# A change to a kernel

A Trainium2 kernel in raw Bass. Each change is traced through the code before it is run; then its result is given, and at the end why.

## The inputs

From the reference program:

~~~python
D_MODEL = 1024
BATCH = 1
SEQ = 512
DEPTH = 2
N_MIXERS = 2
N_CONV_LAYERS = (DEPTH + 1) // 2
N_ATTN_LAYERS = DEPTH // 2
CONV_WIDTH = 3
N_HEADS = 16
HEAD_DIM = D_MODEL // N_HEADS
GRID_W = 64
WIN_H_MAX = 8
WIN_W = 16
D_FF = 4 * D_MODEL
NORM_EPS = 1e-6
kernel_name = "hybrid_shortconv_natten2d_encoder"
_drawn_inputs = setup_inputs
def setup_inputs(seed: int = 0) -> dict:
    key = jax.random.key(seed)
    ks = jax.random.split(key, 16)
    d = D_MODEL
    f32 = jnp.float32
    nrm = lambda k, shp, s: jax.random.normal(k, shp, f32) * s
    return {
        "x": nrm(ks[0], (BATCH, SEQ, d), 1.0),
        "norm_mix": 1.0 + nrm(ks[1], (DEPTH, d), 0.05),
        "conv_w_in": nrm(ks[2], (N_CONV_LAYERS, d, 3 * d), d ** -0.5),
        "conv_w": nrm(ks[3], (N_CONV_LAYERS, CONV_WIDTH, d), CONV_WIDTH ** -0.5),
        "conv_w_out": nrm(ks[4], (N_CONV_LAYERS, d, d), d ** -0.5),
        "attn_w_qkv": nrm(ks[5], (N_ATTN_LAYERS, d, 3 * d), d ** -0.5),
        "attn_rpb": nrm(ks[6], (N_ATTN_LAYERS, N_HEADS, 2 * WIN_H_MAX - 1, 2 * WIN_W - 1), 0.5),
        "attn_w_o": nrm(ks[7], (N_ATTN_LAYERS, d, d), d ** -0.5),
        "norm_mlp": 1.0 + nrm(ks[8], (DEPTH, d), 0.05),
        "mlp_w_up": nrm(ks[9], (DEPTH, d, D_FF), d ** -0.5),
        "mlp_w_down": nrm(ks[10], (DEPTH, D_FF, d), D_FF ** -0.5),
        "norm_final": 1.0 + nrm(ks[11], (d,), 0.05),
    }
def setup_inputs(seed=0):
    import zlib
    import numpy as np
    out = dict(_drawn_inputs(seed))
    spreads = {}
    factors = {}
    for name, (base, spread) in spreads.items():
        noise = np.random.default_rng([zlib.crc32(name.encode()), seed]).standard_normal(out[name].shape)
        drawn = base * np.exp(spread * noise) if base else spread * noise
        out[name] = __import__('jax').numpy.asarray(drawn.astype(out[name].dtype))
    for name, factor in factors.items():
        out[name] = (out[name] * factor).astype(out[name].dtype)
    return out
~~~

## The kernel

This version passes the check below. Parts that the changes do not touch are left out, as marked.

~~~python
import concourse.bass as bass
from concourse import mybir
from contextlib import ExitStack
P = 128
D = 1024
SEQ = 512
KT = D // P
HEADS = 16
HD = D // HEADS
ROWS, GW, WIN = 8, 64, 16
CHUNKS = 4
EPS = 1e-6
MLP_UNITS = 22 + 28 * (CHUNKS - 1)
W_CV = 0
W_B = 16
W_OUT = 24
W_MLP0 = 38
W_V = W_MLP0 + MLP_UNITS
W_QK = W_V + 14
W_WO = W_QK + 16
W_MLP1 = W_WO + 14
W_END = W_MLP1 + MLP_UNITS
SLOTS = 4
X_SLOTS = 4
NORMAL = ("P1", "P2", "P6", "P5", "P7", "P3", "P4")
# ... lines 26 to 33 stand in the diff
N_SECOND = 1 + 2 * CHUNKS
ENDS = (0, CHUNKS, 2 * CHUNKS)
STARTS = (0, 1, CHUNKS + 1)
BY_UNIT = (0, 1, CHUNKS + 1)
FIRST_BANK = {"P1": 0, "P6": 0, "P7": 0, "P4": 0, "P5": 2, "P3": 2, "P2": 4}
UP_BANK = {"P1": 6, "P6": 6, "P7": 6, "P4": 6, "P5": 2, "P3": 2, "P2": 0}
X_SLOT_OF = {"P1": 0, "P2": 1, "P6": 2, "P5": 3}
TARGET = {"P1": (0, 0), "P2": (0, 0), "P6": (0, 1), "P5": (1, 1), "P7": (1, 1), "P3": (0, 1), "P4": (1, 0)}
# ... lines 42 to 60 left out
Y_ROLES = ("Y11", "Y12", "Y21", "Y22")
# ... lines 62 to 104 left out
def qk_unit(j, i):
    return W_QK + 2 * j + i if j else W_V + 4 + i
# ... lines 107 to 136 left out
def encoder(nc, x, x_tok, wave, weights, blocks, sevens, small, gains, rpb, out):
# ... lines 138 to 140 left out
    with ctx:
        def sb(name, shape, dt=f32):
            return ctx.enter_context(nc.sbuf_tensor(name, shape, dt))
        def sem(name):
            return ctx.enter_context(nc.semaphore(name))
        xs = sb("xs", [P, 4, D])
        a_h = sb("a_h", [P, KT, SEQ], f32r)
        a_l = sb("a_l", [P, KT, SEQ], f32r)
        with nc.sbuf_tensor("raw", [P, 6 * D], f32) as raw_all:
            pass
# ... lines 151 to 156 stand in the diff
        gb = sb("gb", [P, D])
        ones = sb("ones", [P, P])
        ident = sb("ident", [P, P])
# ... lines 160 to 165 left out
        def stage(k):
            return raw_all[:, 4 * P * k:4 * P * (k + 1)].rearrange("p (s n) -> p s n", s=4)
# ... lines 168 to 172 left out
        S1 = big[:, 4096:5120].rearrange("p (k t) -> p k t", k=4)
        S2 = big[:, 5120:6144].rearrange("p (k t) -> p k t", k=4)
# ... lines 175 to 177 left out
        def block4(ap):
            return ap.rearrange("p (k t) -> p k t", k=4)
# ... lines 180 to 197 left out
        masked = big[:, 4096:4096 + 2 * BIAS_W]
        sqx = xs.rearrange("p t (a n) -> p (t a) n", a=2)
        xn = [big[:, 4096:5120], big[:, 5120:6144], big[:, 0:1024], big[:, 1024:2048]]
        v_tile = [big[:, 6144 + D * t:6144 + D * (t + 1)] for t in range(4)]
        v_shift = [big[:, 10240 + D * s:10240 + D * (s + 1)] for s in range(4)]
        V_AT = [(v_tile[0], v_tile[1]), (v_shift[0], v_shift[1]), (v_shift[1], v_shift[2]),
                (v_shift[2], v_shift[3])]
        q_h, q_l, k_h, k_l = (sx[:, 4096 + 512 * i:4608 + 512 * i] for i in range(4))
        prob = [big[:, 15360 + PROB_W * n:15360 + PROB_W * (n + 1)] for n in range(2)]
        probT = [big[:, 4096 + D * n:4096 + D * (n + 1)] for n in range(2)]
        head_bias = [big[:, 2 * BIAS_W * n:2 * BIAS_W * (n + 1)].rearrange("p (h k) -> p h k", h=2) for n in range(2)]
        BIAS_AT = [0, 8 * 24, 8 * 24, 8 * 55]
        h_h = hx[:, 0:4096].rearrange("p (k t) -> p k t", k=KT)
        h_l = hx[:, 4096:8192].rearrange("p (k t) -> p k t", k=KT)
# ... lines 212 to 220 stand in the diff
            return (a_l if low else a_h)[:, k:k + 4, t:t + 256]
        def v_part(name, low):
            if name in ("P1", "P2", "P4"):
                return x_quarter({"P1": "X11", "P2": "X12", "P4": "X22"}[name], low)
            at = 2 * D * {"P5": 0, "P6": 1, "P7": 2, "P3": 3}[name] + D * low
            return block4(hx[:, at:at + D])
        def v_out(half, f):
            return big[:, 6144 + 2048 * half:8192 + 2048 * half].rearrange("p (t n) -> p t n", t=2)[:, :, 512 * f:512 * f + 512]
        def s_part(name, low):
            k, t = {"S1": (0, 0), "S2": (4, 0), "S4": (0, 256)}[name]
            return (a_l if low else a_h)[:, k:k + 4, t:t + 256]
        def wo_part(name, low):
            if name in ("P5", "P6", "P3"):
                return s_part({"P5": "S1", "P6": "S2", "P3": "S4"}[name], low)
# ... lines 235 to 245 left out
        def up_pair(name):
            return block4(banks[:, 512 * UP_BANK[name]:512 * UP_BANK[name] + 1024])
        score, tposed, attn_out = [bank[2:4], [bank[1], bank[7]]], bank[4:6], bank[6]
        attn_last = bank[7]
        sums, spread = bank[7][:, 0:4], bank[6]
# ... lines 251 to 256 stand in the diff
            return banks[:, b:b + 1024].rearrange("p (t n) -> p t n", t=2)
        def q_bank(j):
            return 0 if j else 2
# ... lines 260 to 272 left out
        t_dram = [nc.dram_tensor(f"t_sums{i}", [4, P, 2 * D + 16], f32, kind="Internal").ap()[:, :, 0:2 * D] for i in range(2)]
# ... lines 274 to 278 left out
        gb_in = sem("gb_in")
        y_first = {role: sem(f"{role}_first") for role in Y_ROLES}
# ... lines 281 to 287 stand in the diff
        bias_in = [sem(f"bias_in{n}") for n in range(2)]
        stored = sem("stored")
# ... lines 290 to 302 left out
        taken = sem("taken")
# ... lines 304 to 335 left out
        tr_done = sem("tr_done")
# ... lines 337 to 341 left out
        banks_zero = sem("banks_zero")
# ... lines 343 to 357 left out
        s3_hi = sem("s3_hi")
        s3_lo = sem("s3_lo")
# ... lines 360 to 366 stand in the diff
        t_made = [sem(f"t_made{i}") for i in range(2)]
        v_copy = sem("v_copy")
        v_add = sem("v_add")
        v_sum = sem("v_sum")
        v_hi = sem("v_hi")
        v_lo = sem("v_lo")
# ... lines 373 to 377 left out
        def loaded(q, role):
            return (y_in[role], 16 * q) if q else (y_first[role], 16)
        def source(w):
# ... lines 381 to 386 left out
            role, there, count = {"P1": ("Y11", *loaded(q, "Y11")), "P2": ("Y21", *loaded(q, "Y21")),
# ... lines 388 to 405 left out
        def _(sp):
            sp.dma_start(par[:], small).then_inc(par_in, 16)
            for k in range(KT):
                sp.dma_start(xT[:, k, :], x[k]).then_inc(x_in[k], 16)
                if k:
                    sp.dma_start(raw_all[:, 4 * P * k:4 * P * (k + 1)], wave[k]).then_inc(first_in[k], 16)
# ... lines 412 to 419 left out
            def load_ring(first, last):
                for r in range(first, last):
                    sp.wait_ge(w_split, UNIT_OF_RING[r - 4] + 1)
                    if UNIT_OF_RING[r] in (W_V, W_WO):
                        sp.wait_ge(t_made[0 if UNIT_OF_RING[r] == W_V else 1], 16 * 4)
                    sp.dma_start(raw_all[:, D * (r % 4):D * (r % 4 + 1)], ring_source(r)).then_inc(raw_in[r % 4], 16)
# ... lines 426 to 429 left out
            def load_matrix(q, roles=LOAD_ORDER):
                before = {at: role for role, at in ROOMS[q - 1].items()}
                for role in roles:
                    was = before[ROOMS[q][role]]
                    if q == SEQ_ATTN:
                        sp.wait_ge(pv_done, 2 * KT)
                        sp.wait_ge(s_lo["S4"], 2)
# ... lines 437 to 445 left out
                    sp.dma_start(room[ROOMS[q][role]], blocks[q, Y_ROLES.index(role)]).then_inc(y_in[role], 16)
# ... lines 447 to 470 left out
        def _(pool):
            def add_sums(q):
                at = ROOMS[q]
                pool.wait_ge(t_sum, 2 * q + 2)
                pool.wait_ge(w_split, part_end(q, "P1"))
                pool.dma_start(room[at["Y11"]], room[at["T2"]], accum_op=ALU.add).then_inc(t3_in, 16)
                pool.wait_ge(w_split, part_end(q, "P2"))
                pool.dma_start(room[at["Y21"]], room[at["T2"]], accum_op=ALU.add).then_inc(t4_in, 16)
            def load_bias(j):
                if j > 1:
                    pool.wait_ge(s_free, 2 * (j - 1))
                pool.dma_start(head_bias[j % 2], bias_dram[:, 2 * j:2 * j + 2, :]).then_inc(bias_in[j % 2], 16)
# ... lines 483 to 495 left out
                pool.dma_start(bias_dram[:, 2 * j:2 * j + 2, :], masked.rearrange("p (h k) -> p h k", h=2)
                               ).then_inc(masked_out, 16)
# ... lines 498 to 503 stand in the diff
                for blk in (0, 1, 3):
                    col = WIN * blk + c
                    start = min(max(col - WIN // 2, 0), GW - WIN)
                    at, first = start - KEYS[blk][0], start - col + WIN - 1
# ... lines 508 to 557 stand in the diff
            last = N_SECOND - 1
            pool.wait_ge(gb_in, 16)
            pool.wait_ge(xb_lo, 7 * by_block(last) + 7)
            for t in range(2):
                pool.wait_ge(adds, adds_after(last, "P2") - 1 + t)
                pool.tensor_tensor(xg[t][:, 0:512], xs[:, t, 0:512], gb[:, 0:512], ALU.mult).then_inc(xg_ready, 1)
            pool.wait_ge(adds, adds_after(last, "P3"))
# ... lines 565 to 571 left out
        def _(pe):
# ... lines 573 to 576 left out
            def unit(w, b, half=None, ready=None, ks=range(KT)):
                wh, wl = first_form(wh_all, w), first_form(wl_all, w)
                cols = slice(0, SEQ) if half is None else slice(256 * half, 256 * half + 256)
                pe.wait_ge(w_split, w + 1)
                for k in ks:
                    if ready is not None:
                        pe.wait_ge(a_ready, ready + max(k + 1, 2))
                    last = three(bank[b][:, cols], wh[:, k, :], wl[:, k, :], a_h[:, k, cols], a_l[:, k, cols],
                                 k == 0, k == KT - 1, half is not None)
                if half != 0 and KT - 1 in ks:
                    last.then_inc(unit_done, 1)
            def transposes(n, half):
                for t in range(2):
                    pe.wait_ge(xn_odd if t else xn_even, 2 * (n - 1) + half + 1)
                    for k in range(KT):
# ... lines 592 to 594 left out
                        if t and k % 2:
                            last.then_inc(tr_done, 1)
            def second(tc):
                order = order_of(tc)
                for pos, name in enumerate(order):
# ... lines 600 to 619 left out
                    if name == "P4":
                        pe.wait_ge(adds, adds_after(tc, "P3" if tc in ENDS else "P7"))
# ... lines 622 to 652 left out
            def up_seven(n, c):
# ... lines 654 to 656 left out
                for pos, name in enumerate(order):
# ... lines 658 to 664 left out
                    if name in IN_ORDER:
                        pe.wait_ge(in_lo, 4 * n + IN_ORDER.index(name) + 1)
# ... lines 667 to 703 left out
            def v_blocks(name, ks):
                xh, xl = v_part(name, False), v_part(name, True)
                for k in ks:
                    w = W_V + V_UNIT[name] + k // 2
                    wh, wl = second_form(wh_all, w), second_form(wl_all, w)
                    pe.wait_ge(w_split, w + 1)
                    for t in range(2):
                        last = three(bank[V_BANK[name] + t][:], xh[:, k, P * t:P * t + P], xl[:, k, P * t:P * t + P],
                                     wh[:, k % 2, :], wl[:, k % 2, :], k == 0 and name in ("P1", "P2", "P4", "P5"), k == 3, True)
                    if k % 2:
                        last.then_inc(unit_done, 1)
# ... lines 715 to 720 stand in the diff
                for n, b in enumerate(HALVES[half]):
                    c0, nk = KEYS[b]
                    keys = slice(ROWS * c0, ROWS * (c0 + nk))
                    for q, k in ((q_h, k_h), (q_h, k_l), (q_l, k_h)):
                        for par_ in range(2):
                            rows = slice(HD * par_, HD * par_ + HD)
# ... lines 727 to 729 left out
            def prob_transposes(half, j):
                if j == 0:
                    pe.wait_ge(banks_zero, 2)
# ... lines 733 to 735 left out
                for par_ in range(2):
                    for n, b in enumerate(HALVES[half]):
                        at = prob_at(half, par_, n).start
                        for c, (_, width) in enumerate(CHUNKS_OF[b]):
                            t = 2 * n + c
                            last = nc.tensor.transpose(tposed[par_][0:width, P * t:P * t + P],
                                                       prob[half][:, at + P * c:at + P * c + width], ident[:])
                last.then_inc(t_done, 1)
            def values(half, j):
                pe.wait_ge(pt_ready, 2 * j + (half + 1))
                pe.wait_ge(pt_ready_o, 2 * j + (half + 1))
                if half == 0:
                    if j <= 4:
                        pe.wait_ge(hh_hi, j)
# ... lines 750 to 756 stand in the diff
                            rows = slice(HD * par_, HD * par_ + HD)
                            feats = slice(P * j + HD * par_, P * j + HD * par_ + HD)
# ... lines 759 to 811 left out
            for w in range(5, W_OUT):
                if w < 20:
                    pe.wait_ge(taken, w - 3)
                else:
                    pe.wait_ge(h_ready, w - 19)
                unit(w, w % 4)
# ... lines 818 to 820 left out
            v_blocks("P1", range(4))
            pe.wait_ge(a_ready, a_place(2, 0) + KT)
            v_blocks("P2", range(2))
            transposes(2, 1)
            v_blocks("P2", range(2, 4))
# ... lines 826 to 852 stand in the diff
                prob_transposes(1, j)
                values(0, j)
# ... lines 855 to 878 left out
            pe.wait_ge(s_lo["S2"], 2)
            o_blocks("P6", range(4))
            pe.wait_ge(s_lo["S1"], 2)
# ... lines 882 to 886 left out
            pe.wait_ge(s_lo["S4"], 2)
# ... lines 888 to 897 left out
        def _(act):
            def hi(w):
# ... lines 900 to 904 left out
                nc.scalar.activation(wh_all[:, w % SLOTS, :], src, ACT.Copy).then_inc(w_hi, 1)
            def x_first(tc, m):
# ... lines 907 to 909 left out
                nc.scalar.activation(x_part(tc, m // 4, False)[:, m % 4, :], hraw[:, m, 0:256], ACT.Copy).then_inc(x_hi, 1)
            def x_sums(tc, k):
# ... lines 912 to 914 left out
                nc.scalar.activation(x_part(tc, pos_of(tc, "P6"), False)[:, k, :], S2[:, k, :], ACT.Copy).then_inc(x_hi, 1)
                nc.scalar.activation(x_part(tc, pos_of(tc, "P5"), False)[:, k, :], S1[:, k, :], ACT.Copy).then_inc(x_hi, 1)
            def x_rest(tc, pos):
# ... lines 918 to 920 left out
                nc.scalar.activation(x_part(tc, pos, False), src, ACT.Copy).then_inc(x_hi, 1)
# ... lines 922 to 930 left out
            def normalised(n, t):
                act.wait_ge(rms_ready, 2 * (n - 1) + t // 2 + 1)
                nc.scalar.activation(xn[t], xs[:, t, :], ACT.Copy, scale=nrm[:, 5, t:t + 1]).then_inc(xn_even, 1)
# ... lines 934 to 938 left out
            def last_result(t):
                act.wait_ge(xw_ready, t + 1)
                act.wait_ge(rms_ready, 8 + t)
                nc.scalar.activation(xn[2 + t][:, 512:D], xw[t], ACT.Copy, scale=nrm[:, 5, 2 + t:3 + t]).then_inc(out_act, 1)
            def a_round(n, half):
                at = slice(256 * half, 256 * half + 256)
                for k in range(KT):
                    act.wait_ge(tr_done, 8 * (n - 1) + 4 * half + k // 2 + 1)
                    src = bank[norm_banks(n, half)[k // 2]][:, 256 * (k % 2):256 * (k % 2) + 256]
                    nc.scalar.activation(a_h[:, k, at], src, ACT.Copy, scale=gain(n, k)).then_inc(a_hi, 1)
            def x_block(tc, name):
                pos = pos_of(tc, name)
                if name in ("P5", "P6", "P7", "P3"):
                    act.wait_ge(sb_ready, 4 * by_block(tc) + {"P5": 1, "P7": 2, "P6": 3, "P3": 4}[name])
                else:
                    act.wait_ge(xb_ready, 4 * by_block(tc) + {"P4": 1, "P1": 2, "P2": 4}[name])
                if name != "P4" and pos >= 3:
                    act.wait_ge(unit_done, product_end(tc, pos - 3))
                nc.scalar.activation(x_part(tc, pos, False), block_source(tc, pos), ACT.Copy).then_inc(xb_hi, 1)
            def in_round(n, i):
                act.wait_ge(in_sum, 4 * n + i + 1)
                act.wait_ge(t_stored, 16 * 2)
                nc.scalar.activation(u_part(IN_ORDER[i], False), sum_raw[(1, 0, 1, 0)[i]], ACT.Copy).then_inc(in_hi, 1)
# ... lines 962 to 965 left out
            def up_seven(n, c):
                tb, tc = 3 * n + c - 1, 1 + CHUNKS * n + c
                first = MATRIX[7 * n + 2 * c][0]
                for pos in range(7):
# ... lines 970 to 974 left out
                    if pos == 0:
                        nc.scalar.activation(X_BLOCK["X22"], up_pair("P1"), ACT.Copy).then_inc(up_copy, 1)
# ... lines 977 to 980 left out
                    elif pos == 2:
                        nc.scalar.activation(X_BLOCK["X21"], up_pair("P6"), ACT.Copy).then_inc(up_copy, 1)
                    elif pos == 3:
                        nc.scalar.activation(X_BLOCK["X11"], up_pair("P5"), ACT.Copy).then_inc(up_copy, 1)
# ... lines 985 to 991 left out
                        act.wait_ge(c_sum, 3 * tb + 3)
                        relu_square(tb, 2, X_BLOCK["X21"], X_BLOCK["X21"])
# ... lines 994 to 1002 stand in the diff
                for pos in range(7 if n is None else 5):
                    for u in range(2):
# ... lines 1005 to 1012 stand in the diff
                        if pos < 2:
                            x_rest(tc, pos + 4)
# ... lines 1015 to 1021 left out
                act.wait_ge(adds, adds_after(tc, "P3"))
# ... lines 1023 to 1028 left out
                else:
                    act.wait_ge(xg_ready, 3)
                    act.wait_ge(rms_ready, 7)
                    nc.scalar.activation(xn[1], xg[1], ACT.Copy, scale=nrm[:, 5, 1:2]).then_inc(out_act, 1)
# ... lines 1033 to 1039 left out
                for t in range(2):
                    act.wait_ge(adds, adds_after(tc, "P7") + t + 1)
                    squares(n, 2 + t, 0)
                    if n == 4:
                        last_root(t)
                        if t == 0:
                            act.wait_ge(xg_ready, 4)
                            nc.scalar.activation(xn[0], xg[0], ACT.Copy, scale=nrm[:, 5, 0:1]).then_inc(out_act, 1)
# ... lines 1048 to 1059 left out
            def mlp(n):
                tc = 1 + CHUNKS * n
                for m in range(KT):
# ... lines 1063 to 1065 left out
                    hi(w + 4)
                    act.wait_ge(relu_done, 8 * n + m + 1)
                    nc.scalar.activation(hraw[:, m, :], hraw[:, m, :], ACT.Square).then_inc(h_ready, 1)
# ... lines 1069 to 1076 stand in the diff
                for c in range(1, CHUNKS):
                    up_seven(n, c)
                    second(tc + c)
            act.dma_start(raw_all[:, 0:4 * P], wave[0]).then_inc(first_in[0], 16)
            act.wait_ge(const_ready, 1)
            nc.scalar.activation(tok[:, 4, :], ones[:, 0:4], ACT.Copy)
            act.wait_ge(first_in[0], 16)
            nc.scalar.activation(wave_h[:, :, 0, :], stage(0), ACT.Copy).then_inc(piece_hi, 1)
            act.wait_ge(par_in, 16)
            for k in range(KT):
                act.wait_ge(x_in[k], 16)
                nc.scalar.activation(a_h[:, k, :], xT[:, k, :], ACT.Copy, scale=gain(0, k)).then_inc(a_hi, 1)
                if k:
                    act.wait_ge(first_in[k], 16)
                    nc.scalar.activation(wave_h[:, :, k, :], stage(k), ACT.Copy).then_inc(piece_hi if k < 4 else w_hi, 1)
# ... lines 1092 to 1094 left out
            nc.scalar.activation(wh_all[:, 0, 0:512], raw_all[:, 0:512], ACT.Copy).then_inc(half_hi, 1)
            act.wait_ge(var_ready, 1)
            nc.scalar.activation(tok[:, 1, :], tok[:, 0, :], ACT.Sqrt).then_inc(std_ready, 1)
            act.wait_ge(unit_done, 1)
# ... lines 1099 to 1111 stand in the diff
                act.wait_ge(unit_done, qk_unit(j, 0) + 1)
                nc.scalar.activation(q_h, bank[q_bank(j)][:], ACT.Copy, scale=HD ** -0.5).then_inc(qk_hi, 1)
            def round_k(j):
                act.wait_ge(unit_done, qk_unit(j, 1) + 1)
                nc.scalar.activation(k_h, bank[k_bank(j)][:], ACT.Copy).then_inc(qk_hi, 1)
            def v_got(name, half, f):
                act.wait_ge(unit_done, W_V + V_UNIT[name] + 2)
# ... lines 1119 to 1125 stand in the diff
            hi(W_V + 6)
            hi(W_V + 7)
            v_round(0)
# ... lines 1129 to 1146 left out
            for j in range(KT):
# ... lines 1148 to 1156 left out
                def evacuate(half):
                    act.wait_ge(t_done, 2 * j + (half + 1))
                    nc.scalar.activation(probT[half][:, 0:512], tposed[0][:], ACT.Copy).then_inc(pt_ready, 1)
                def s3_round(k):
                    act.wait_ge(s3_ready, k + 1)
                    nc.scalar.activation(h_h[:, k, 0:256], s3_room[:, k, :], ACT.Copy).then_inc(s3_hi, 1)
                def s_round(name, ks):
                    nc.scalar.activation(s_part(name, False)[:, ks, :], s_raw[name][:, ks, :], ACT.Copy).then_inc(s_hi[name], 1)
# ... lines 1165 to 1170 left out
                hi(W_QK + 2 * j + 6)
# ... lines 1172 to 1174 left out
                round_k(j + 1)
                evacuate(1)
# ... lines 1177 to 1182 stand in the diff
                    nc.scalar.activation(h_h[:, j, :], attn_out[:], ACT.Copy).then_inc(hh_hi, 1)
            hi(W_WO + 4)
            act.wait_ge(attn_free, 3)
            act.wait_ge(unit_done, W_WO)
            s_round("S2", slice(0, 3))
            evacuate(0)
            hi(W_WO + 5)
            s_round("S1", slice(0, 3))
            s_round("S4", slice(0, 3))
# ... lines 1192 to 1195 left out
            nc.scalar.activation(h_h[:, KT - 1, 0:256], attn_out[:, 0:256], ACT.Copy).then_inc(hh_hi, 1)
# ... lines 1197 to 1201 left out
            nc.scalar.activation(h_h[:, KT - 1, 256:512], attn_last[:, 256:512], ACT.Copy).then_inc(hh_hi, 1)
# ... lines 1203 to 1227 left out
        def _(dve):
# ... lines 1229 to 1233 left out
            def lo(w):
# ... lines 1235 to 1239 left out
                nc.vector.tensor_tensor(wl_all[:, s, :], src, wh_all[:, s, :].bitcast(f32), ALU.subtract).then_inc(w_split, 1)
            def rest(tc, pos, ks, src, count):
                dve.wait_ge(x_hi, 19 * by_unit(tc) + count)
                nc.vector.tensor_tensor(x_part(tc, pos, True)[:, ks, :], src,
                                        x_part(tc, pos, False)[:, ks, :].bitcast(f32), ALU.subtract).then_inc(x_lo, 1)
# ... lines 1245 to 1251 left out
            def sums_of_x(tc, m):
# ... lines 1253 to 1256 left out
                nc.vector.tensor_tensor(S1[:, k, :], hraw[:, k, right], hraw[:, m, right], ALU.add).then_inc(chain, 1)
# ... lines 1258 to 1260 left out
                nc.vector.tensor_tensor(S2[:, k, :], hraw[:, k, left], S1[:, k, :], ALU.subtract).then_inc(chain, 1)
                nc.vector.tensor_tensor(hraw[:, k, right], hraw[:, k, right], hraw[:, k, left], ALU.subtract)
                dve.wait_ge(chain, steps[0])
                nc.vector.tensor_tensor(hraw[:, m, left], hraw[:, m, left], S2[:, k, :], ALU.add).then_inc(s_ready, 1)
# ... lines 1265 to 1269 left out
            def sums_of_y(q, i):
                at = ROOMS[q]
                if i == 0:
                    dve.wait_ge(*loaded(q, "Y12"))
                    dve.wait_ge(*loaded(q, "Y11"))
                    nc.vector.tensor_tensor(room[at["Y12"]], room[at["Y12"]], room[at["Y11"]], ALU.subtract).then_inc(t_sum, 1)
                else:
                    dve.wait_ge(*loaded(q, "Y22"))
                    if q:
                        dve.wait_ge(w_split, part_end(q - 1, "P4" if q in (1, SEQ_ATTN) else "P3"))
                    dve.wait_ge(t_sum, 2 * q + 1)
                    nc.vector.tensor_tensor(room[at["T2"]], room[at["Y12"]], room[at["Y22"]], ALU.subtract).then_inc(t_sum, 1)
# ... lines 1282 to 1284 left out
            def in_sums(n, i):
# ... lines 1286 to 1291 left out
                    link(nc.vector.tensor_tensor(t0, t0, u_part("P1", False).bitcast(f32), ALU.subtract))
                elif i == 2:
                    nc.vector.tensor_tensor(t0, t0, u_part("P1", True).bitcast(f32), ALU.subtract).then_inc(in_sum, 1)
# ... lines 1295 to 1297 left out
                elif i == 4:
                    nc.vector.tensor_tensor(t1, t0, t1, ALU.subtract).then_inc(in_sum, 1)
# ... lines 1300 to 1304 left out
            def in_rest(n, i):
                dve.wait_ge(in_hi, 4 * n + i + 1)
                nc.vector.tensor_tensor(u_part(IN_ORDER[i], True), sum_raw[(1, 0, 1, 0)[i]],
                                        u_part(IN_ORDER[i], False).bitcast(f32), ALU.subtract).then_inc(in_lo, 1)
# ... lines 1309 to 1312 left out
            def x_block(tc, name):
                pos = pos_of(tc, name)
                dve.wait_ge(xb_hi, 7 * by_block(tc) + block_count(tc, name))
                nc.vector.tensor_tensor(x_part(tc, pos, True), block_source(tc, pos), x_part(tc, pos, False).bitcast(f32),
                                        ALU.subtract).then_inc(xb_lo, 1)
            def s_block(tc, i):
# ... lines 1319 to 1323 left out
                elif i == 1:
                    nc.vector.tensor_tensor(x21, x21, x11, ALU.subtract).then_inc(sb_ready, 1)
                elif i == 2:
                    dve.wait_ge(sb_ready, 4 * tb + 1)
                    nc.vector.tensor_tensor(x11, x11, x22, ALU.subtract).then_inc(sb_ready, 1)
# ... lines 1329 to 1359 left out
            def add(index, t, f, b):
                if index > 1:
                    dve.wait_ge(adds, index - 1)
# ... lines 1363 to 1416 left out
            def a_rest(n, half):
                at = slice(256 * half, 256 * half + 256)
                for k in range(KT):
                    dve.wait_ge(a_hi, a_place(n, half) + (k | 1) + 1)
                    src = bank[norm_banks(n, half)[k // 2]][:, 256 * (k % 2):256 * (k % 2) + 256]
                    nc.vector.scalar_tensor_tensor(out=a_l[:, k, at], in0=src, scalar=gain(n, k),
                                                   in1=a_h[:, k, at].bitcast(f32), op0=ALU.mult,
                                                   op1=ALU.subtract).then_inc(a_ready, 1)
# ... lines 1425 to 1514 left out
            def scaled(w, b, dst):
                dve.wait_ge(unit_done, w + 1)
                nc.vector.tensor_tensor(dst, bank[b][:], rstd, ALU.mult).then_inc(taken, 1)
# ... lines 1518 to 1526 left out
            for k in range(KT):
                dve.wait_ge(a_hi, k + 1)
                nc.vector.scalar_tensor_tensor(out=a_l[:, k, :], in0=xT[:, k, :], scalar=gain(0, k),
                                               in1=a_h[:, k, :].bitcast(f32), op0=ALU.mult,
                                               op1=ALU.subtract).then_inc(a_ready, 1)
# ... lines 1532 to 1558 left out
            nc.vector.tensor_tensor(wl_all[:, 0, 512:1024], raw_all[:, 512:1024], wh_all[:, 0, 512:1024].bitcast(f32),
                                    ALU.subtract).then_inc(w_split, 1)
# ... lines 1561 to 1564 left out
            for m in range(KT):
# ... lines 1566 to 1576 left out
                dve.wait_ge(taken, w + 2)
# ... lines 1578 to 1603 left out
            def soft_scores(half, j):
                done = 2 * j + (half + 1)
                dve.wait_ge(s_done, done)
                dve.wait_ge(bias_in[j % 2], 16 * (j // 2 + 1))
                nc.vector.memset(stat[:, half, 2, :], 0.0)
                for par_ in range(2):
                    for n, b in enumerate(HALVES[half]):
                        q = 2 * par_ + n
                        last = nc.vector.tensor_tensor_reduce(
                            out=prob[half][:, prob_at(half, par_, n)], in0=score[half][par_][:, score_at(half, n)],
                            in1=head_bias[j % 2][:, par_, BIAS_AT[b]:BIAS_AT[b] + ROWS * KEYS[b][1]],
                            scale=1.0, scalar=-3e38, op0=ALU.add, op1=ALU.max,
                            accum_out=stat[:, half, 0, q:q + 1])
                last.then_inc(s_free, 1)
                dve.wait_ge(s_free, done)
                nc.vector.tensor_scalar(stat[:, half, 1, :], stat[:, half, 0, :], -1.0, None,
                                        ALU.mult).then_inc(neg_ready, 1)
            def normalise(half, j):
                done = 2 * j + (half + 1)
                dve.wait_ge(exp_done, done)
                nc.vector.reciprocal(stat[:, half, 3, :], stat[:, half, 2, :]).then_inc(inv_ready, 1)
                dve.wait_ge(inv_ready, done)
                for par_ in range(2):
                    for n in range(2):
                        t = prob[half][:, prob_at(half, par_, n)]
                        q = 2 * par_ + n
                        last = nc.vector.tensor_scalar(t, t, stat[:, half, 3, q:q + 1], None, ALU.mult)
                last.then_inc(p_ready, 1)
            def evacuate(half, j):
                dve.wait_ge(t_done, 2 * j + (half + 1))
                nc.vector.tensor_copy(probT[half][:, 512:1024], tposed[1][:]).then_inc(pt_ready_o, 1)
            def take_q(j):
                dve.wait_ge(qk_hi, 2 * j + 1)
                nc.vector.scalar_tensor_tensor(out=q_l, in0=bank[q_bank(j)][:], scalar=HD ** -0.5, in1=q_h.bitcast(f32),
                                               op0=ALU.mult, op1=ALU.subtract).then_inc(taken, 1)
            def take_k(j):
                dve.wait_ge(qk_hi, 2 * j + 2)
                nc.vector.tensor_tensor(k_l, bank[k_bank(j)][:], k_h.bitcast(f32), ALU.subtract).then_inc(taken, 1)
            def v_plus(name, half, f, count):
                dve.wait_ge(unit_done, W_V + V_UNIT[name] + 2)
                dve.wait_ge(v_copy, count)
                dst = v_out(half, f)
                nc.vector.tensor_tensor(dst, v_pair(name), dst, ALU.add).then_inc(v_add, 1)
            def x_raw(i, name):
                link(nc.vector.tensor_tensor(v_raw[i], x_quarter(name, False).bitcast(f32),
# ... lines 1649 to 1656 stand in the diff
            x_raw(0, "X21")
            x_raw(1, "X22")
            nc.vector.tensor_tensor(v_raw[1], v_raw[0], v_raw[1], ALU.add).then_inc(v_sum, 1)
            lo(W_V + 6)
            v_plus("P2", 0, 0, 1)
            v_rest(0)
            lo(W_V + 7)
            x_raw(2, "X11")
            take_q(0)
            dve.wait_ge(v_lo, 1)
# ... lines 1667 to 1693 stand in the diff
                                        ALU.subtract).then_inc(hh_lo, 1)
            def s1_sum(k):
                link(nc.vector.tensor_tensor(s_raw["S1"][:, k, :], attn_out[:, 0:256], s_raw["S1"][:, k, :], ALU.add))
            def s2_sum(k):
                return nc.vector.tensor_tensor(s_raw["S2"][:, k, :], s_raw["S2"][:, k, :], s_raw["S1"][:, k, :], ALU.subtract)
            def s4_sum(k):
                dve.wait_ge(s3_lo, k + 1)
                src = attn_last if k == 3 else attn_out
                nc.vector.tensor_tensor(s_raw["S4"][:, k, :], src[:, 256:512], s_raw["S2"][:, k, :],
                                        ALU.add).then_inc(attn_free, 1)
            def s_rest(name, ks):
                dve.wait_ge(s_hi[name], 1 if ks.start == 0 else 2)
                nc.vector.tensor_tensor(s_part(name, True)[:, ks, :], s_raw[name][:, ks, :],
                                        s_part(name, False)[:, ks, :].bitcast(f32), ALU.subtract).then_inc(s_lo[name], 1)
            def s3_rest(k):
                dve.wait_ge(s3_hi, k + 1)
                nc.vector.tensor_tensor(h_l[:, k, 0:256], s3_room[:, k, :], h_h[:, k, 0:256].bitcast(f32),
                                        ALU.subtract).then_inc(s3_lo, 1)
            def input_sums(j):
                if j < 4:
                    dve.wait_ge(raw_h, j + 1)
                    nc.vector.tensor_tensor(s3_room[:, j, :], h_raw[:, j, 0:256], h_raw[:, j, 256:512],
                                            ALU.subtract).then_inc(s3_ready, 1)
                    dve.wait_ge(hh_hi, j + 1)
                    nc.vector.tensor_tensor(h_l[:, j, 256:512], h_raw[:, j, 256:512], h_h[:, j, 256:512].bitcast(f32),
                                            ALU.subtract).then_inc(hh_lo, 1)
                else:
                    h_rest(j, slice(0, 512))
                    s1_sum(j - 4)
                    link(s2_sum(j - 4))
# ... lines 1724 to 1732 stand in the diff
                if j:
                    input_sums(j - 1)
                normalise(1, j)
                take_q(j + 1)
                lo(W_QK + 2 * j + 6)
# ... lines 1738 to 1742 left out
            soft_scores(0, j)
            soft_scores(1, j)
            normalise(0, j)
# ... lines 1746 to 1861 left out
~~~

## The check

Each version is built for the chip and then run in the instruction-level simulator with its race detector on. The run must end, and the outputs must be finite and agree with the reference within bounds. A version can fail by a data race, a semaphore race, a deadlock, NaN or inf, wrong values, a read of memory that it has not written, or a refusal by the build. The simulator fills memory that was never written with NaN and refuses most reads of bytes that still belong to an earlier tile.

## Change 1, to the kernel above

~~~diff
--- before.py
+++ after.py
@@ -26,8 +26,8 @@
 LAST = ("P1", "P2", "P5", "P6", "P3", "P7", "P4")
 INNER = ("P1", "P5", "P6", "P2", "P7", "P3", "P4")
 INNER_LAST = ("P1", "P5", "P6", "P2", "P3", "P7", "P4")
-V_UNIT = {"P1": 0, "P2": 2, "P4": 6, "P5": 8, "P6": 10, "P7": 12, "P3": 14}
-V_BANK = {"P1": 4, "P6": 4, "P7": 4, "P2": 6, "P5": 6, "P3": 6, "P4": 0}
+V_UNIT = {"P1": 0, "P2": 2, "P4": 6, "P5": 8, "P6": 10, "P3": 12, "P7": 14}
+V_BANK = {"P1": 6, "P6": 6, "P7": 6, "P2": 4, "P5": 2, "P3": 2, "P4": 0}
 WO_ORDER = ("P1", "P7", "P4", "P6", "P5", "P2", "P3")
 PART = {"P1": "Y11", "P7": "T3", "P4": "T4", "P6": "T2", "P5": "T1", "P2": "Y21", "P3": "Y22"}
 WO_BANK = {"P1": (0, 2), "P6": (0, 2), "P7": (3, 1), "P4": (3, 1), "P5": (7, 4), "P3": (7, 4), "P2": (5, 6)}
@@ -151,6 +151,8 @@
         sx = sb("sx", [P, 6 * D], f32r)
         wh_all = sb("w_h", [P, SLOTS, D], f32r)
         wl_all = sb("w_l", [P, SLOTS, D], f32r)
+        with nc.sbuf_tensor("early", [P, 8 * D], f32) as early:
+            pass
         hx = sb("hx", [P, 8 * D], f32r)
         big = sb("big", [P, 18 * D])
         par = sb("par", [P, 8 * KT])
@@ -212,9 +214,9 @@
         h_raw = big[:, 8192:10240].rearrange("p (k t) -> p k t", k=4)
         s_raw = {"S1": h_raw[:, :, 0:256], "S2": h_raw[:, :, 256:512], "S4": block4(big[:, 14336:15360])}
         s3_room = s_raw["S4"]
-        negated = raw_all[:, 4 * D:6 * D]
-        v_raw = [block4(big[:, 14336 + D * i:15360 + D * i]) for i in range(3)]
-        V_SUM = {"S1": v_raw[1], "S2": v_raw[1], "S3": v_raw[0], "S4": v_raw[2]}
+        negated = [raw_all[:, 4 * D:6 * D]] + [early[:, 2 * D * i:2 * D * i + 2 * D] for i in (1, 2, 3)]
+        v_raw = [block4(big[:, 14336 + D * i:15360 + D * i]) for i in range(4)]
+        V_SUM = {"S1": v_raw[1], "S2": v_raw[1], "S3": v_raw[0], "S4": v_raw[3]}
         V_X = {"X11": (0, 0), "X12": (4, 0), "X21": (0, 256), "X22": (4, 256)}
         def x_quarter(name, low):
             k, t = V_X[name]
@@ -251,6 +253,8 @@
         def norm_banks(n, half):
             if n == 3:
                 return [(0, 2, 3, 1), (4, 5, 6, 7)][half]
+            if n == 2:
+                return [(6, 7, 4, 5), (2, 3, 0, 1)][half]
             return [(4, 5, 6, 7), (2, 3, 0, 1)][half]
         def v_pair(name):
             b = 512 * V_BANK[name]
@@ -281,7 +285,7 @@
         y_in = {role: sem(f"{role}_in") for role in Y_ROLES}
         t3_in = sem("t3_in")
         t4_in = sem("t4_in")
-        v_in = sem("v_in")
+        v_in = [sem(f"v_in{f}") for f in range(2)]
         rows_in = sem("rows_in")
         masked_out = sem("masked_out")
         tiles_in = sem("tiles_in")
@@ -360,7 +364,7 @@
         s2_last = sem("s2_last")
         s_hi = {name: sem(f"{name}_hi") for name in ("S1", "S2", "S4")}
         s_lo = {name: sem(f"{name}_lo") for name in ("S1", "S2", "S4")}
-        seven_in = sem("seven_in")
+        seven_in = [sem(f"seven_in{i}") for i in range(4)]
         negatives = sem("negatives")
         t_copied = sem("t_copied")
         t_stored = sem("t_stored")
@@ -498,6 +502,12 @@
             for role in LOAD_ORDER:
                 pool.dma_start(room[ROOMS[0][role]], blocks[0, Y_ROLES.index(role)]).then_inc(y_first[role], 16)
             pool.dma_start(gb[:], gains).then_inc(gb_in, 16)
+            for i in range(2):
+                for u, role in enumerate(("Y11", "Y22")):
+                    pool.dma_start(negated[2 * i + u], sevens[i, Y_ROLES.index(role)]).then_inc(seven_in[2 * i + u], 16)
+            for i in range(2):
+                for t, role in ((0, "Y12"), (2, "Y11"), (3, "Y21")):
+                    pool.dma_start(t_dram[i][t], sevens[i, Y_ROLES.index(role)]).then_inc(t_copied, 16)
             pool.wait_ge(rows_in, 16 * ROWS)
             pool.wait_ge(masked_out, 16 * KT)
             for c in range(WIN):
@@ -508,50 +518,37 @@
                     dst = bias_dram[8 * c:8 * c + 8, :, BIAS_AT[blk] + 8 * at:BIAS_AT[blk] + 8 * at + 128]
                     src = rows_dram[:, :, first:first + WIN, :].rearrange("h r c k -> r h (c k)")
                     pool.dma_start(dst, src).then_inc(tiles_in, 16)
-            def negative_in(i, role):
-                pool.dma_start(negated, sevens[i, Y_ROLES.index(role)]).then_inc(seven_in, 16)
-            def t1_made(i):
-                pool.wait_ge(negatives, 2 * i + 1)
-                pool.dma_start(t_dram[i][0], negated, accum_op=ALU.add).then_inc(t_made[i], 16)
+            pool.wait_ge(negatives, 4)
+            for i in range(2):
+                pool.dma_start(t_dram[i][1], negated[2 * i + 1]).then_inc(t_stored, 16)
+            pool.wait_ge(t_copied, 16 * 6)
+            for i in range(2):
+                pool.dma_start(t_dram[i][0], negated[2 * i], accum_op=ALU.add).then_inc(t_made[i], 16)
+            pool.wait_ge(t_stored, 16 * 2)
+            for i in range(2):
                 pool.wait_ge(t_made[i], 16)
-            def t2_made(i):
-                pool.wait_ge(negatives, 2 * i + 2)
-                pool.dma_start(t_dram[i][1], negated).then_inc(t_stored, 16)
-                pool.wait_ge(t_stored, 16 * (i + 1))
                 pool.dma_start(t_dram[i][1], t_dram[i][0], accum_op=ALU.add).then_inc(t_made[i], 16)
-            def t34_made(i):
+            add_sums(0)
+            for i in range(2):
                 pool.wait_ge(t_made[i], 16 * 2)
                 for t in (2, 3):
                     pool.dma_start(t_dram[i][t], t_dram[i][1], accum_op=ALU.add).then_inc(t_made[i], 16)
-            negative_in(0, "Y11")
-            for i in range(2):
-                for t, role in ((0, "Y12"), (2, "Y11"), (3, "Y21")):
-                    pool.dma_start(t_dram[i][t], sevens[i, Y_ROLES.index(role)]).then_inc(t_copied, 16)
-            pool.wait_ge(t_copied, 16 * 6)
-            t1_made(0)
-            negative_in(0, "Y22")
-            t2_made(0)
-            negative_in(1, "Y11")
-            t34_made(0)
-            add_sums(0)
-            t1_made(1)
-            negative_in(1, "Y22")
-            t2_made(1)
-            t34_made(1)
             for q in range(1, SEQ_ATTN):
                 add_sums(q)
             pool.wait_ge(w_split, second_first(CHUNKS) + 14)
             pool.memset(v_shift[3][HD:P, :], 0.0).then_inc(shift_zero, 1)
+            pool.wait_ge(tiles_in, 16 * 3 * WIN)
+            pool.wait_ge(tr_done, 16)
+            load_bias(0)
+            load_bias(1)
+            pool.wait_ge(v_add, 4)
             for half in range(2):
-                pool.wait_ge(v_add, 3 + half)
                 f = slice(512 * half, 512 * half + 512)
                 for s in range(4):
                     if s:
-                        pool.dma_start(v_shift[s - 1][HD:P, f], v_tile[s][0:HD, f]).then_inc(v_in, 16)
-                    pool.dma_start(v_shift[s][0:HD, f], v_tile[s][HD:P, f]).then_inc(v_in, 16)
-            pool.wait_ge(tiles_in, 16 * 3 * WIN)
-            pool.wait_ge(tr_done, 16)
-            for j in range(KT):
+                        pool.dma_start(v_shift[s - 1][HD:P, f], v_tile[s][0:HD, f]).then_inc(v_in[half], 16)
+                    pool.dma_start(v_shift[s][0:HD, f], v_tile[s][HD:P, f]).then_inc(v_in[half], 16)
+            for j in range(2, KT):
                 load_bias(j)
             for q in range(SEQ_ATTN, N_MATRIX):
                 add_sums(q)
@@ -715,6 +712,8 @@
             def scores(half, j):
                 if half == 0:
                     pe.wait_ge(taken, 16 + 2 * (j + 1))
+                    if j == 0:
+                        pe.wait_ge(v_add, 2)
                 elif j == 0:
                     pe.wait_ge(v_add, 4)
                 pe.wait_ge(s_free, 2 * j)
@@ -750,7 +749,7 @@
                     else:
                         pe.wait_ge(attn_free, j - 4)
                     pe.wait_ge(shift_zero, 1)
-                    pe.wait_ge(v_in, 16 * 7 * (1 if j < 4 else 2))
+                    pe.wait_ge(v_in[j // 4], 16 * 7)
                 for n, b in enumerate(HALVES[half]):
                     for c in range(2):
                         for par_ in range(2):
@@ -826,27 +825,27 @@
             unit(qk_unit(0, 0), q_bank(0), ready=a_place(2, 1))
             unit(qk_unit(0, 1), k_bank(0))
             v_blocks("P4", range(4))
-            pe.wait_ge(v_add, 1)
+            pe.wait_ge(taken, 16 + 2)
             pe.wait_ge(v_lo, 1)
             v_blocks("P5", range(4))
             pe.wait_ge(v_copy, 1)
             pe.wait_ge(v_lo, 2)
             v_blocks("P6", range(4))
+            pe.wait_ge(v_copy, 3)
+            pe.wait_ge(v_lo, 3)
+            v_blocks("P3", range(4))
             pe.wait_ge(v_copy, 4)
-            pe.wait_ge(v_lo, 3)
+            pe.wait_ge(v_lo, 4)
             v_blocks("P7", range(4))
-            pe.wait_ge(v_copy, 3)
-            pe.wait_ge(v_lo, 4)
-            v_blocks("P3", range(4))
             for j in range(KT - 1):
                 scores(0, j)
                 if j == 0:
                     pe.wait_ge(v_copy, 2)
-                    unit(qk_unit(1, 0), q_bank(1), ks=range(2))
+                    unit(qk_unit(1, 0), q_bank(1), ks=range(6))
                 scores(1, j)
                 if j:
                     pe.wait_ge(taken, 16 + 2 * j + 1)
-                unit(W_QK + 2 * j + 2, q_bank(j + 1), ks=range(0 if j else 2, KT))
+                unit(W_QK + 2 * j + 2, q_bank(j + 1), ks=range(0 if j else 6, KT))
                 prob_transposes(0, j)
                 pe.wait_ge(s_free, 2 * j + 2)
                 unit(W_QK + 2 * j + 3, k_bank(j + 1))
@@ -994,9 +993,6 @@
                     else:
                         relu_square(tb, 3, up_pair("P4"), X_BLOCK["X12"])
                         x_block(tc, "P6")
-            def negate(i):
-                act.wait_ge(seven_in, 16 * (i + 1))
-                nc.scalar.activation(negated, negated, ACT.Copy, scale=-1.0).then_inc(negatives, 1)
             def second(tc):
                 first, n = second_first(tc), {0: 1, CHUNKS: 2, 2 * CHUNKS: 4}.get(tc)
                 order = order_of(tc)
@@ -1005,8 +1001,6 @@
                         hi(first + 2 * pos + u + 4)
                         if (pos, u) == (0, 0) and tc in BY_UNIT:
                             x_sums(tc, 3)
-                    if tc == 0 and pos == 2:
-                        negate(2)
                     if tc in BY_UNIT:
                         if tc and pos == 4:
                             in_round((tc - 1) // CHUNKS, 2)
@@ -1069,8 +1063,6 @@
                     x_first(tc, m)
                     if m > 4:
                         x_sums(tc, m - 5)
-                    if n == 0 and m == 1:
-                        negate(3)
                     if m in (5, 6):
                         in_round(n, m - 5)
                 second(tc)
@@ -1099,13 +1091,19 @@
             nc.scalar.activation(wh_all[:, 0, 512:1024], raw_all[:, 512:1024], ACT.Copy).then_inc(w_hi, 1)
             for w in range(5, W_B + 4):
                 hi(w)
+                if w >= W_B:
+                    act.wait_ge(seven_in[w - W_B], 16)
+                    t = negated[w - W_B]
+                    nc.scalar.activation(t, t, ACT.Copy, scale=-1.0).then_inc(negatives, 1)
             for m in range(KT):
                 hi(W_B + m + 4)
+                if m == 4:
+                    act.wait_ge(t_stored, 16 * 2)
+                    act.wait_ge(t_made[0], 16)
+                    act.wait_ge(t_made[1], 16)
                 x_first(0, m)
                 if m > 4:
                     x_sums(0, m - 5)
-                if m in (0, 4):
-                    negate(m // 4)
             second(0)
             mlp(0)
             def round_q(j):
@@ -1119,7 +1117,7 @@
                 nc.scalar.activation(v_out(half, f), v_pair(name), ACT.Copy).then_inc(v_copy, 1)
             def v_round(i):
                 act.wait_ge(v_sum, i + 1)
-                nc.scalar.activation(v_part(("P5", "P6", "P7", "P3")[i], False), V_SUM[("S1", "S2", "S3", "S4")[i]],
+                nc.scalar.activation(v_part(("P5", "P6", "P3", "P7")[i], False), V_SUM[("S1", "S2", "S4", "S3")[i]],
                                      ACT.Copy).then_inc(v_hi, 1)
             hi(W_V + 5)
             v_got("P1", 0, 0)
@@ -1177,6 +1175,8 @@
                 hi(W_QK + 2 * j + 7)
                 act.wait_ge(pv_done, 2 * j + 2)
                 if j < 4:
+                    act.wait_ge(v_in[0], 16 * 7)
+                    act.wait_ge(v_in[1], 16 * 7)
                     nc.scalar.activation(h_raw[:, j, :], attn_out[:], ACT.Copy).then_inc(raw_h, 1)
                     nc.scalar.activation(h_h[:, j, 256:512], attn_out[:, 256:512], ACT.Copy).then_inc(hh_hi, 1)
                 else:
@@ -1649,8 +1649,8 @@
                                              x_quarter(name, True).bitcast(f32), ALU.add))
             def v_rest(i):
                 dve.wait_ge(v_hi, i + 1)
-                name = ("P5", "P6", "P7", "P3")[i]
-                nc.vector.tensor_tensor(v_part(name, True), V_SUM[("S1", "S2", "S3", "S4")[i]],
+                name = ("P5", "P6", "P3", "P7")[i]
+                nc.vector.tensor_tensor(v_part(name, True), V_SUM[("S1", "S2", "S4", "S3")[i]],
                                         v_part(name, False).bitcast(f32), ALU.subtract).then_inc(v_lo, 1)
             lo(W_V + 5)
             dve.wait_ge(a_ready, a_place(2, 1) + KT)
@@ -1667,27 +1667,25 @@
             nc.vector.tensor_tensor(v_raw[1], v_raw[2], v_raw[1], ALU.subtract).then_inc(v_sum, 1)
             lo(W_V + 8)
             take_k(0)
-            nc.vector.tensor_tensor(v_raw[0], v_raw[0], v_raw[2], ALU.subtract).then_inc(v_sum, 1)
+            x_raw(3, "X12")
             lo(W_V + 9)
             v_rest(1)
-            dve.wait_ge(v_sum, 3)
-            x_raw(2, "X12")
+            dve.wait_ge(v_sum, 2)
+            nc.vector.tensor_tensor(v_raw[3], v_raw[3], v_raw[1], ALU.add).then_inc(v_sum, 1)
             lo(W_V + 10)
-            nc.vector.tensor_tensor(v_raw[2], v_raw[2], v_raw[1], ALU.add).then_inc(v_sum, 1)
+            nc.vector.tensor_tensor(v_raw[0], v_raw[0], v_raw[2], ALU.subtract).then_inc(v_sum, 1)
             lo(W_V + 11)
+            dve.wait_ge(v_add, 1)
+            for b in tposed:
+                nc.vector.memset(b[:], 0.0).then_inc(banks_zero, 1)
             v_rest(2)
             lo(W_V + 12)
             v_rest(3)
             for w in range(W_V + 13, W_V + 16):
                 lo(w)
-            v_plus("P7", 1, 1, 3)
-            v_plus("P7", 1, 0, 3)
-            dve.wait_ge(v_add, 3)
-            for b in tposed:
-                nc.vector.memset(b[:], 0.0).then_inc(banks_zero, 1)
+            v_plus("P3", 0, 1, 4)
             lo(W_V + 16)
             lo(W_V + 17)
-            v_plus("P3", 0, 1, 4)
             def h_rest(j, at, src=attn_out):
                 dve.wait_ge(hh_hi, j + 1 + at.start // 256)
                 nc.vector.tensor_tensor(h_l[:, j, at], src[:, at], h_h[:, j, at].bitcast(f32),
@@ -1724,9 +1722,14 @@
                     s4_sum(j - 4)
             for j in range(KT - 1):
                 soft_scores(0, j)
-                soft_scores(1, j)
-                normalise(0, j)
-                if j == 0:
+                if j:
+                    soft_scores(1, j)
+                    normalise(0, j)
+                else:
+                    v_plus("P7", 1, 0, 4)
+                    v_plus("P7", 1, 1, 4)
+                    normalise(0, j)
+                    soft_scores(1, j)
                     lo(W_QK + 4)
                 lo(W_QK + 2 * j + 5)
                 evacuate(0, j)
~~~

### Trace

1. Hunks in order.
- Tables: `V_UNIT` swaps P3/P7 (12 and 14). `V_BANK` becomes P1, P6, P7 in 6-7, P2 in 4-5, P5, P3 in 2-3, P4 in 0-1.
- `early`, [P, 8D] f32, is opened and closed just before `hx`, so it names the bytes of `hx`.
- `negated` becomes four pieces (raw_all[4D:6D], early[2D:8D]); `v_raw` gains a fourth piece; S4 moves to v_raw[3].
- `norm_banks(2)` half 0 becomes (6,7,4,5).
- `v_in` splits in two, `seven_in` in four.
- Pool: early loads of `negated`, a new order of T sums, bias 0 and 1 before the shifts, one `v_add` 4 wait.
- PE: new `v_add` 2 wait in `scores(0,0)`, `v_in[j // 4]`, P3 before P7, `taken` 18 before P5, ks split at 6.
- ACT: negation at w=16..19, waits at m==4, waits on `v_in` before `h_raw`, new v_round order.
- DVE: sums reordered, memset of banks 4-5 earlier, P7 adds inside j=0.

2. Who else holds bytes of `negated` when the DMAs land? Piece 0 is raw_all[4D:6D]; `stage(k)` reaches 4P*8 = 4D and the ring `D * (r % 4)` ends at 4D, so piece 0 is clear of both. Pieces 1..3 are hx[2D:8D]. The first printed later writers are the x parts; four slots of 2D fit `X_SLOTS = 4`. P1 is slot 0, which no piece touches. P2 is slot 1, first written by `x_first(0, 4)`. Lines among 160-197 are left out, so early uses of hx there cannot be ruled out.

3. Does the m==4 wait cover every reader of the pieces? Pieces 1 and 3 are read by DMAs counted in `t_stored` (two, total 32). Pieces 0 and 2 are read by the first increment of each `t_made[i]`. The second on each is issued only after `pool.wait_ge(t_made[i], 16)`, so the value 16 can only mean the first is complete. `x_sums` starts at m=5, after these waits, and DVE's low parts follow `x_hi`. No reader is left uncovered.

4. T sums. The six copies are all waited by `t_copied` 96 before any accumulate. T1: t_dram[i][0] = Y12 - Y11. T2: t_dram[i][1] holds -Y22 (waited by `t_stored` 32), then T1 is added after `t_made` 16. T3, T4 add T2 after `t_made` 32. The total is 64, which the SP ring waits for. The Trainium skill's DMA page says an accumulate must wait for the earlier DMA's semaphore on the same bytes; each one here does.

5. Could ACT and Pool wait on each other? ACT at w=16 waits for `seven_in[0]`, whose DMA precedes `rows_in`. Pool then waits `negatives` 4, which ACT supplies at w=16..19 before any m. ACT at m=4 needs the first T DMAs, issued before `add_sums(0)`. T3/T4 come after `add_sums(0)`, whose waits lie in the `W_OUT` weights; the SP needs 64 only at W_V and W_WO. Pool lines 483-497 before the loads are partly left out; the printed order shows no cycle.

6. V banks and accumulation. `v_blocks` starts a fresh group at k==0 only for P1, P2, P4, P5, so P6 and P7 add onto P1, and P3 onto P5. New banks keep P1, P6, P7 together in 6-7, and P5, P3 in 2-3. Old waits show copies in the order P1, P4, P5, P6. P6 waits `v_copy` 1 (P1 saved), P3 waits 3 (P5 saved), P7 waits 4 (P6 saved). P7's result adds to P4's and P5's copies, P3's to P6's. The sums agree.

7. Is each bank free at its first V write? P1 now takes 6-7, the first two of the new `norm_banks(2, 0)`, as 4-5 were before; its wait is in lines 818-820, left out, but the same k's are in the first two banks. P2 in 4-5 waits for all of half 0. P5 overwrites 2-3, with q in bank 2; the new wait `taken` 18 covers both `take_q(0)` and `take_k(0)`, each of which follows ACT's read through `qk_hi`.

8. Does `taken` 18 close a cycle? `take_k(0)` stands after `lo(W_V + 8)`, whose slot is freed by unit W_V+4, the q unit, already done. It needs `round_k(0)` on ACT, in lines left out in part. DVE's `lo(W_V + 9)`, which P5 needs, already followed `take_k(0)`, so `round_k(0)` cannot stand after P5's completion in the passing code. No printed line forms a cycle.

9. Sums on DVE. v_raw[1] = X21+X22, then S2 = X11 - v_raw[1] after `v_lo` 1. v_raw[3] = X12 + S2 after `v_sum` 2. v_raw[0] = X21 - X11, with v_raw[2] no longer overwritten. `v_sum` order is S1, S2, S4, S3; v_round and v_rest use P5, P6, P3, P7 with those. PE's third block is P3 (`v_lo` 3), the fourth P7 (`v_lo` 4). v_raw[3] ends at 14336 + 4096 = 18432 = 18D, inside `big`. `prob` overlaps v_raw[1] and v_raw[2], but is written only after `s_done`, which PE gives after its `v_lo` 4 wait, and ACT's reads finished through `v_hi`.

10. Banks 4-5 zeroing. P2 is their last V user; `dve.wait_ge(v_add, 1)` follows its read, and prob_transposes waits `banks_zero` 2.

11. Attention start. scores(0,0) writes 2-3 after `v_add` 2, P3's add; its s_done lets soft_scores(0,0) run. scores(1,0) writes 1 and 7: bank 1 is free through `v_copy` 2, bank 7 through `v_add` 4. DVE reaches the P7 adds after soft_scores(0,0), which needs only `bias_in[0]`. That load is now issued before Pool's wait on `v_add` 4; in the reverse order it would hang. normalise(0,0) needs ACT's exp of half 0 only. unit qk(1,0) is split 0..5 and 6..7 in bank 0, and the scores between touch 1 and 7, so its bits survive.

12. Early bias. head_bias overlaps xn[2], xn[3] in big[0:2048]; `tr_done` 16 still precedes it. Later loads keep `s_free`.

13. Shifts and h_raw. v_in[half] collects 7 DMAs = 112, the exact wait. values at j<4 uses v_in[0], later v_in[1]. h_raw is big[8192:10240], which is v_tile[2] and [3], sources of the shifts. j=0 could have overwritten half 1's source; ACT now waits both semaphores before writing. The hazard closes there.

14. Weighing. No fault was found in the printed lines. The riskiest access is `early` over `hx`; for later writers, the m==4 waits on `t_stored` and `t_made` close it. Next is P5 into 2-3, closed by `taken` 18. Doubt remains over unseen early users of hx. A pass is forecast.

Verdict before the run: it passes the check (chance of passing: 82 in 100).

### Result

The version passed the check.

## Why change 1 passed

A near version failed with a semaphore race:

~~~text
SemaphoreRace: PE (I-4154) waits for semaphore $133 v_in >= 112, which can be met by Pool (I-547) (incremented it to 16), Pool (I-548) (incremented it to 32), Pool (I-549) (incremented it to 48), Pool (I-550) (incremented it to 64), Pool (I-551) (incremented it to 80), Pool (I-552) (incremented it to 96), Pool (I-553) (incremented it to 112) and also by Pool (I-554) (incremented it to 128), Pool (I-555) (incremented it to 144), Pool (I-556) (incremented it to 160), Pool (I-557) (incremented it to 176), Pool (I-558) (incremented it to 192), Pool (I-559) (incremented it to 208), Pool (I-560) (incremented it to 224): on hardware the wait may pass after either.
~~~

From that version to this one:

~~~diff
--- before.py
+++ after.py
@@ -286,5 +286,5 @@
         t3_in = sem("t3_in")
         t4_in = sem("t4_in")
-        v_in = sem("v_in")
+        v_in = [sem(f"v_in{f}") for f in range(2)]
         rows_in = sem("rows_in")
         masked_out = sem("masked_out")
@@ -547,6 +547,6 @@
                 for s in range(4):
                     if s:
-                        pool.dma_start(v_shift[s - 1][HD:P, f], v_tile[s][0:HD, f]).then_inc(v_in, 16)
-                    pool.dma_start(v_shift[s][0:HD, f], v_tile[s][HD:P, f]).then_inc(v_in, 16)
+                        pool.dma_start(v_shift[s - 1][HD:P, f], v_tile[s][0:HD, f]).then_inc(v_in[half], 16)
+                    pool.dma_start(v_shift[s][0:HD, f], v_tile[s][HD:P, f]).then_inc(v_in[half], 16)
             for j in range(2, KT):
                 load_bias(j)
@@ -750,5 +750,5 @@
                         pe.wait_ge(attn_free, j - 4)
                     pe.wait_ge(shift_zero, 1)
-                    pe.wait_ge(v_in, 16 * 7 * (1 if j < 4 else 2))
+                    pe.wait_ge(v_in[j // 4], 16 * 7)
                 for n, b in enumerate(HALVES[half]):
                     for c in range(2):
@@ -1176,4 +1176,6 @@
                 act.wait_ge(pv_done, 2 * j + 2)
                 if j < 4:
+                    act.wait_ge(v_in[0], 16 * 7)
+                    act.wait_ge(v_in[1], 16 * 7)
                     nc.scalar.activation(h_raw[:, j, :], attn_out[:], ACT.Copy).then_inc(raw_h, 1)
                     nc.scalar.activation(h_h[:, j, 256:512], attn_out[:, 256:512], ACT.Copy).then_inc(hh_hi, 1)
~~~

The place most easily broken is the shift copy. The change puts one `pool.wait_ge(v_add, 4)` ahead of both halves, and Pool waits for no shift DMA between the halves, so all fourteen can be in flight together. On a single `v_in`, the first half's target is 16 * 7 = 112 and the full count is 224. The near version's message says exactly this: `v_in >= 112` can be met by I-547 to I-553 and also by I-554 to I-560, the second half's DMAs. The DMA page gives the rule: engines finish independently, and when DMAs in flight share a semaphore a later one's increments can fill an earlier one's count. Values could then read `v_shift` columns that have not landed.

`then_inc(v_in[half], 16)` with `pe.wait_ge(v_in[j // 4], 16 * 7)` keeps it right: each semaphore receives only its own seven DMAs, so 112 is its full count.

The same hunks add ACT's waits on both semaphores before `h_raw`, big[8192:10240], which is `v_tile[2]` and `v_tile[3]`, the sources of some shifts. `values(0, j)` for j below 4 waits only for `v_in[0]`, so without them nothing in the printed lines orders the second half's copies from `v_tile[2]` before ACT's write at j=1. That second hazard is not named in the message; not run.

The trace in hindsight. The forecast was right. Step 13 decided it: "v_in[half] collects 7 DMAs = 112, the exact wait", and it also closed the `h_raw` overwrite with ACT's two waits. Step 14 ranked `early` and P5 as riskiest rather than the shift semaphores, though step 13 had closed them. One sentence of step 13 is false: "j=0 could have overwritten half 1's source". `h_raw[:, 0, :]` is big[8192:8704], the first 512 columns of `v_tile[2]`, which half 0 copies; half 1's sources lie under j=1 and j=3. The waits close the hazard all the same. Steps 2, 5, 7 and 8 rested partly on left-out lines: early users of hx, Pool's lines around the row loads, P1's wait, and the place of `round_k(0)`. The pass settles those doubts for the simulator's race and deadlock checks, not for a chip.

To carry over. When two groups of DMAs on one semaphore can be in flight together, check that any wait for the first group's count can be met only by that group, and that writers over the DMAs' sources wait for both groups.
